# A change to a kernel

A Trainium2 kernel in Tile for eight cores. Each change is traced through the code before it is run; then its result is given, and at the end why.

## The inputs

From the reference program:

~~~python
D_MODEL = 1024
BATCH = 1
SEQ = 2048
DEPTH = 2
EPS = 1e-6
D_LRU = 384
LRU_HEADS = 6
LRU_HEAD_DIM = D_LRU // LRU_HEADS
CONV_WIDTH = 4
LRU_C = 8.0
MLA_HEADS = 6
QK_NOPE_DIM = 64
QK_ROPE_DIM = 32
V_HEAD_DIM = 64
D_MLA = MLA_HEADS * V_HEAD_DIM
Q_LORA_RANK = 384
KV_LORA_RANK = 256
ROPE_BASE = 10000.0
Q_BLOCK = 128
POOL_WINDOWS = (2, 4, 8, 16)
POOL_GROUP_DIM = 64
D_POOL = POOL_GROUP_DIM * len(POOL_WINDOWS)
D_MIX = D_LRU + D_MLA + D_POOL
IN_SIZES = (D_LRU, D_LRU, Q_LORA_RANK, KV_LORA_RANK, QK_ROPE_DIM, D_MLA, D_POOL, D_POOL)
D_IN = sum(IN_SIZES)
kernel_name = "hybrid_lru_mla_pool_trunk"
_drawn_inputs = setup_float32
def setup_float32(seed: int = 0) -> dict:
    key = jax.random.key(0)
    ks = jax.random.split(key, 20)
    def nrm(k, shape, scale):
        return scale * jax.random.normal(k, shape, jnp.float32)
    u = jax.random.uniform(ks[9], (DEPTH, D_LRU), jnp.float32, minval=0.9, maxval=0.999)
    s = u ** (1.0 / LRU_C)
    lru_lambda = jnp.log(s) - jnp.log1p(-s)
    return {
        "x": nrm(ks[0], (BATCH, SEQ, D_MODEL), 1.0),
        "norm_g": 1.0 + nrm(ks[1], (DEPTH, D_MODEL), 0.02),
        "w_in": nrm(ks[2], (DEPTH, D_MODEL, D_IN), D_MODEL ** -0.5),
        "conv_w": nrm(ks[3], (DEPTH, CONV_WIDTH, D_LRU), CONV_WIDTH ** -0.5),
        "conv_b": nrm(ks[4], (DEPTH, D_LRU), 0.01),
        "w_rg": nrm(ks[5], (DEPTH, LRU_HEADS, LRU_HEAD_DIM, LRU_HEAD_DIM), LRU_HEAD_DIM ** -0.5),
        "b_rg": nrm(ks[6], (DEPTH, D_LRU), 0.01),
        "w_ig": nrm(ks[7], (DEPTH, LRU_HEADS, LRU_HEAD_DIM, LRU_HEAD_DIM), LRU_HEAD_DIM ** -0.5),
        "b_ig": nrm(ks[8], (DEPTH, D_LRU), 0.01),
        "lru_lambda": lru_lambda,
        "q_norm_g": 1.0 + nrm(ks[10], (DEPTH, Q_LORA_RANK), 0.02),
        "w_uq": nrm(ks[11], (DEPTH, Q_LORA_RANK, MLA_HEADS * (QK_NOPE_DIM + QK_ROPE_DIM)), Q_LORA_RANK ** -0.5),
        "kv_norm_g": 1.0 + nrm(ks[12], (DEPTH, KV_LORA_RANK), 0.02),
        "w_ukv": nrm(ks[13], (DEPTH, KV_LORA_RANK, MLA_HEADS * (QK_NOPE_DIM + V_HEAD_DIM)), KV_LORA_RANK ** -0.5),
        "w_pool": nrm(ks[14], (DEPTH, len(POOL_WINDOWS), POOL_GROUP_DIM, POOL_GROUP_DIM), POOL_GROUP_DIM ** -0.5),
        "pool_scale": 1.0 + nrm(ks[15], (DEPTH, D_POOL), 0.1),
        "w_out": nrm(ks[16], (DEPTH, D_MIX, D_MODEL), D_MIX ** -0.5),
        "final_norm_g": 1.0 + nrm(ks[17], (D_MODEL,), 0.02),
    }
def setup_float32(seed=0):
    import zlib
    import numpy as np
    out = dict(_drawn_inputs(seed))
    spreads = {}
    factors = {'norm_g': 3.911,
     'b_rg': 8.0,
     'b_ig': 8.0,
     'q_norm_g': 8.0,
     'kv_norm_g': 8.0,
     'final_norm_g': 2.876}
    for name, (base, spread) in spreads.items():
        noise = np.random.default_rng([zlib.crc32(name.encode()), seed]).standard_normal(out[name].shape)
        drawn = base * np.exp(spread * noise) if base else spread * noise
        out[name] = __import__('jax').numpy.asarray(drawn.astype(out[name].dtype))
    for name, factor in factors.items():
        out[name] = (out[name] * factor).astype(out[name].dtype)
    return out
def setup_inputs():
    return {k: jnp.asarray(v).astype(jnp.bfloat16) for k, v in setup_float32(0).items()}
~~~

## The kernel

This version passes the check below. Lines that stand in the diff are not repeated here, as marked.

~~~python
# ... lines 1 to 6 stand in the diff
R32 = mybir.dt.float32r
ALU = mybir.AluOpType
AF = mybir.ActivationFunctionType
AX = mybir.AxisListType
G8 = [list(range(8))]
EPS = 1e-6
NEG = -1.0e30
SC = 96.0 ** -0.5
def input_shard_spec():
    return {"x": (None, ("core_a", "core_b", "hbm"), None)}
def _tables():
    pos = np.arange(2048, dtype=np.float64)
    inv = 10000.0 ** (-np.arange(0, 32, 2, dtype=np.float64) / 32)
    ang = inv[:, None] * pos[None, :]
    c, s = np.cos(ang), np.sin(ang)
    trig = np.concatenate([c, c, s, s], 0).astype(np.float32)
    rl, r = np.divmod(np.arange(128), 32)
    rk, kap = np.divmod(np.arange(1024), 256)
    d1 = (256 * (rk[None, :] - rl[:, None]) + kap[None, :] - r[:, None]).astype(np.float32)
    hh, rr = np.divmod(np.arange(64), 32)
    d2 = (128 * hh[None, :] + np.arange(128)[:, None] - rr[None, :]).astype(np.float32)
    thr = np.tile(32.0 * np.arange(8, dtype=np.float32)[None, :], (128, 1))
    ic = np.zeros((128, 2, 2048), np.float32)
    for g, w in enumerate((2, 4, 8, 16)):
        ic[64 * (g % 2):64 * (g % 2) + 64, g // 2, :] = 1.0 / np.minimum(np.arange(1, 2049), w)
    misc = np.concatenate([np.eye(128, dtype=np.float32), thr, d2], 1)
    return trig, d1, ic, misc, np.ones((1, 12288), np.float16)
def kernel(tc, ins, outs):
    nc = tc.nc
    out = outs[0]
    trig_d, d1_d, ic_d, misc_d, ones_d = [nc.inline_tensor(t, name="ctab%d" % i) for i, t in enumerate(_tables())]
    pid = nc.partition_id()
    V, A, T, P, SY = nc.vector, nc.scalar, nc.tensor, nc.gpsimd, nc.sync
    with (
        tc.sbuf_pool(name="const", bufs=1) as cp,
        tc.sbuf_pool(name="wts", bufs=1) as wp,
        tc.sbuf_pool(name="act", bufs=1) as ap,
        tc.sbuf_pool(name="dbl", bufs=2) as dp,
        tc.psum_pool(name="ps", bufs=2) as pp,
        tc.manual_schedule(),
    ):
        def psA(shape, dt=F32, name="psA"):
            return pp.tile(shape, dt, name=name, tag="A")
        def psB(shape, dt=F32, name="psB"):
            return pp.tile(shape, dt, name=name, tag="B")
        def psC(shape, dt=F32, name="psC"):
            return pp.tile(shape, dt, name=name, tag="C")
        def load_g(src, nm):
            g = cp.tile([128, 1024], BF, name=nm, tag="gbc")
            A.dma_start(out=g[:], in_=src.broadcast_to([128, 1024]))
            return g
        def w_tiles(l):
            w = {}
            w["r"] = wp.tile([128, 8, 704], R32, name="wr%d" % l, tag="wr")
            w["in"] = wp.tile([128, 8, 1664], BF, name="win%d" % l, tag="win")
            w["ukv"] = wp.tile([128, 2, 2, 6, 64], R32, name="ukv%d" % l, tag="ukv")
            w["uqa"] = wp.tile([128, 3, 6, 128], R32, name="uqa%d" % l, tag="uqa")
            for nm, nt in (("rg", 3), ("ig", 3), ("pl", 2)):
                w[nm] = wp.tile([128, nt, 128], BF, name="%s%d" % (nm, l), tag=nm)
            return w
        def win_src(l):
            return ins["w_in"][l].rearrange("(k p) n -> p k n", p=128)
        def load_win(w, l):
            src = win_src(l)
            SY.dma_start(out=w["in"][:, :, 0:384], in_=src[:, :, 0:384])
            SY.dma_start(out=w["in"][:, :, 1152:1664], in_=src[:, :, 1824:2336])
            SY.dma_start(out=w["in"][:, :, 384:768], in_=src[:, :, 384:768])
            SY.dma_start(out=w["in"][:, :, 768:1152], in_=src[:, :, 1440:1824])
        def load_bd(w, l):
            for nm, key in (("rg", "w_rg"), ("ig", "w_ig"), ("pl", "w_pool")):
                v = ins[key][l].rearrange("(t two) i j -> two i t j", two=2)
                SY.dma_start(out=w[nm][0:64, :, 0:64], in_=v[0])
                SY.dma_start(out=w[nm][64:128, :, 64:128], in_=v[1])
        def rot_r(w, e):
            e.tensor_scalar(w["r"][:, :, 288:304], w["r"][:, :, 272:288], -1.0, None, op0=ALU.mult)
            e.tensor_copy(w["r"][:, :, 304:320], w["r"][:, :, 256:272])
        def rot_q(w, e):
            u = w["uqa"]
            for k in range(3):
                e.tensor_scalar(u[:, k, :, 96:112], u[:, k, :, 80:96], -1.0, None, op0=ALU.mult)
                e.tensor_copy(u[:, k, :, 112:128], u[:, k, :, 64:80])
        W = w_tiles(0)
        xb = ap.tile([128, 2, 1024], BF, name="xb", tag="PB1")
        stg = cp.tile([128, 12288], BF, name="stg", tag="Kg")
        s_ckv = stg[:, 0:2304].rearrange("p (k n) -> p k n", k=8)
        s_cq = stg[:, 2304:5376].rearrange("p (k n) -> p k n", k=8)
        s_ukv = stg[:, 5376:6912].rearrange("p (k n) -> p k n", k=2)
        s_uq = stg[:, 6912:8640].rearrange("p (k n) -> p k n", k=3)
        misc = cp.tile([128, 200], F32, name="misc")
# ... lines 96 to 110 stand in the diff
        SY.dma_start(out=s_uq, in_=ins["w_uq"][0].rearrange("(k p) n -> p k n", p=128))
        load_win(W, 0)
        for nm in ("rg", "ig", "pl"):
            P.memset(W[nm][:], 0.0)
        load_bd(W, 0)
        d1 = stg[:, 10240:12288].bitcast(F32)
        SY.dma_start(out=d1, in_=d1_d[:, :])
        ic = cp.tile([128, 2, 256], F32, name="ic")
        P.dma_start(out=ic[:], in_=ic_d[:, :, bass.ds(pid * 256, 256)])
        wo = wp.tile([128, 8, 1024], BF, name="wo0", tag="wo")
        SY.dma_start(out=wo[:], in_=ins["w_out"][0].rearrange("(k p) n -> p k n", p=128))
        epsc = cp.tile([128, 1], F32, name="epsc")
        V.memset(epsc[:], EPS)
        onesr = cp.tile([128, 128], R32, name="onesr")
        onesf = ap.tile([128, 128], F32, name="onesf", tag="skv")
        V.memset(onesf[:], 1.0)
        V.tensor_copy(onesr[:], onesf[:])
        ident = cp.tile([128, 128], BF, name="ident")
        identr = cp.tile([128, 128], R32, name="identr")
        ident16 = cp.tile([128, 128], H16, name="ident16")
        V.tensor_copy(identr[:], misc[:, 0:128])
        V.tensor_copy(ident[:], misc[:, 0:128])
        V.tensor_copy(ident16[:], misc[:, 0:128])
        xres = cp.tile([128, 2, 1024], F32, name="xres")
        Vg = cp.tile([128, 8, 2, 390], H16, name="Vg")
        Vs = cp.tile([128, 2, 6, 65], H16, name="Vs")
        P.memset(Vs[:, :, :, 64:65], 2.0)
        halo = cp.tile([128, 9, 40], F32, name="halo")
        P.memset(halo[:, 0:1, :], 0.0)
        Hc = cp.tile([128, 3, 9], F32, name="Hc")
        P.memset(Hc[:, :, 0:1], 0.0)
        hs = ap.tile([128, 40], F32, name="hs")
        P.memset(hs[:, 39:40], 0.0)
        def rsq(dst, src, n, tmp):
            A.activation(tmp, src, AF.Ln, scale=1.0 / n, bias=epsc[:, 0:1])
            A.activation(dst, tmp, AF.Exp, scale=-0.5)
        def norm_scale(src, hf, dst_dt, nm, tg, pool):
            junk = ap.tile([128, 1024], BF, name="junk", tag="junk")
            st = dp.tile([128, 4], F32, name="st")
            A.activation(junk[:], src, AF.Square, accum_out=st[:, 0:1])
            rsq(st[:, 2:3], st[:, 0:1], 1024, st[:, 1:2])
            o = pool.tile([128, 1024], dst_dt, name=nm, tag=tg)
            V.scalar_tensor_tensor(o[:], src, st[:, 2:3], gl[:], op0=ALU.mult, op1=ALU.mult)
            return o
        pvT = cp.tile([128, 3, 32], F32, name="pvT")
        def vec(j, l, t):
            return pvT[:, t, (8 + 2 * j + l):(8 + 2 * j + l) + 1]
        sp4 = cp.tile([128, 3, 2], F32, name="sp4")
        sp8 = cp.tile([128, 3, 2], F32, name="sp8")
        hb = cp.tile([128, 3, 4], F32, name="hb")
        hps = cp.tile([128, 3, 2], F32, name="hps")
        mask1 = cp.tile([128, 1024], BF, name="mask1")
        mask2 = cp.tile([128, 2, 32], BF, name="mask2")
        def setup_vec():
            for t in range(3):
                q = psC([128, 128], BF)
                T.transpose(q[:], pv[:, 128 * t:128 * t + 128], ident[:])
                V.tensor_copy(pvT[:, t, :], q[:, 0:32])
        def setup_rest():
            lam = pvT[:, :, 14:16]
            nl = cp.tile([128, 3, 2], F32, name="nl")
            rl_ = cp.tile([128, 3, 2], F32, name="rl_")
            V.tensor_scalar(rl_[:], lam, -1.0, 0.0, op0=ALU.mult, op1=ALU.max)
            V.scalar_tensor_tensor(nl[:], rl_[:], 2.0, lam, op0=ALU.mult, op1=ALU.add)
            A.activation(nl[:], nl[:], AF.Exp, scale=-1.0)
            A.activation(nl[:], nl[:], AF.Ln, bias=1.0)
            V.tensor_tensor(rl_[:], rl_[:], nl[:], op=ALU.add)
            V.tensor_scalar(sp4[:], rl_[:], -4.0, None, op0=ALU.mult)
            V.tensor_scalar(sp8[:], rl_[:], -8.0, None, op0=ALU.mult)
            V.tensor_scalar(hb[:], pvT[:, :, 10:14], 0.5, None, op0=ALU.mult)
            V.tensor_scalar(hps[:], pvT[:, :, 20:22], 0.5, None, op0=ALU.mult)
            thr = cp.tile([128, 1], F32, name="thr")
            V.tensor_copy(thr[:], misc[:, 128:136][:, bass.ds(pid, 1)])
            V.tensor_scalar(mask1[:], d1, thr[:, 0:1], NEG, op0=ALU.is_gt, op1=ALU.mult)
            V.tensor_scalar(mask2[:].rearrange("p a b -> p (a b)"), misc[:, 136:200], thr[:, 0:1], NEG, op0=ALU.is_gt, op1=ALU.mult)
        xns = {}
        def out_mm(po_, hf, ks, first, last):
            for i, k in enumerate(ks):
                for n in range(2):
                    T.matmul(po_[:, 512 * n:512 * n + 512], yy[:, k, 128 * hf:128 * hf + 128], wo[:, k, 512 * n:512 * n + 512], start=(first and i == 0), stop=(last and i == len(ks) - 1))
        Kg = None
        for l in range(2):
            win, wr = W["in"], W["r"]
            hT = ap.tile([128, 8, 256], H16, name="hT", tag="hTy")
            hr = ap.tile([128, 8, 256], R32, name="hr", tag="T8")
            def front(hf):
                xn = xns[hf]
                for kk in range(2):
                    q = (psB if kk == 0 else psC)([128, 4, 128], R32)
                    for k in range(4):
                        T.transpose(q[:, k, :], xn[:, 128 * (4 * kk + k):128 * (4 * kk + k + 1)], identr[:])
                    hv = hr[:, 4 * kk:4 * kk + 4, 128 * hf:128 * hf + 128]
                    (V.tensor_copy if kk == 0 else A.copy)(hv, q[:])
                    P.tensor_copy(hT[:, 4 * kk:4 * kk + 4, 128 * hf:128 * hf + 128], hv)
                if l == 0 and hf == 0:
                    V.tensor_copy(wr[:, :, 0:288], s_ckv)
                    rot_r(W, V)
                    A.copy(wr[:, :, 320:704], s_cq)
            def projr(dst, off, c0, n):
                for k in range(8):
                    T.matmul(dst, wr[:, k, off:off + 128], hr[:, k, c0:c0 + n], start=(k == 0), stop=(k == 7))
            if l == 0:
# ... lines 213 to 219 stand in the diff
                for k in range(3):
                    P.tensor_copy(W["uqa"][:, k, :, 0:96], s_uq[:, k].rearrange("p (h d) -> p h d", d=96))
                rot_q(W, P)
                front(1)
                pkv = psB([128, 2, 256])
                pkr = psC([128, 256])
                pcq = psA([128, 3, 256])
                for hf in range(2):
                    P.tensor_copy(xres[:, hf, :], xb[:, hf, :])
# ... lines 229 to 234 stand in the diff
                pkr = psC([128, 256])
                pcq = psA([128, 3, 256])
                for t in range(2):
                    projr(pkv[:, t, 0:128], 128 * t, 0, 128)
                projr(pkr[:, 0:128], 192, 0, 128)
                for t in range(3):
                    projr(pcq[:, t, 0:128], 320 + 128 * t, 0, 128)
                front(1)
# ... lines 243 to 270 stand in the diff
            LA = ap.tile([128, 2048], F32, name="LA", tag="PB0")
            LB = ap.tile([128, 1536], F32, name="LB", tag="PB1")
# ... lines 273 to 283 stand in the diff
                    T.matmul(pk[:], W["ukv"][:, k, 0, 2 * hp:2 * hp + 2, :].rearrange("p h d -> p (h d)"), ckn[:, k, :], start=(k == 0), stop=(k == 1))
                A.copy(Ks[0:64, 2 * hp, :], pk[0:64, :])
                V.tensor_copy(Ks[0:64, 2 * hp + 1, :], pk[64:128, :])
            for hf in range(2):
                pvv = psC([128, 6, 64])
                for k in range(2):
                    T.matmul(pvv[:], ckn[:, k, 128 * hf:128 * hf + 128], W["ukv"][:, k, 1], start=(k == 0), stop=(k == 1))
                (V.tensor_copy if hf == 0 else A.copy)(Vs[:, hf, :, 0:64], pvv[:])
            if l == 0:
                Kg = cp.tile([97, 8, 6, 256], H16, name="Kg", tag="Kg")
                setup_rest()
                SY.dma_start(out=Kg[96:97].rearrange("p a b c -> p (a b c)"), in_=ones_d[:, :])
            with tc.collective(replica_groups=G8, shared_outs=[Kg[0:96], Vg[:]], sems=2, stream="kv") as cc:
                i1 = cc.remote_dma_broadcast_einops(Kg[0:96].rearrange("p r h t -> p r (h t)"), Ks[:].rearrange("p h t -> p (h t)"), remote_sem=cc.sems[0], repeat="R p f -> S p R f")
# ... lines 298 to 326 stand in the diff
                for j in range(2):
                    for k in range(3):
                        T.matmul(pq[:, j, :], W["uqa"][:, k, 2 * hp + j, :], cqg[:, k, :], start=(k == 0), stop=(k == 2))
                for j in range(2):
                    A.copy(qs[0:64, :, 2 * hp + j, :], pq[0:64, j, :].rearrange("p (s r) -> p s r", r=32))
                qrt = ap.tile([128, 2, 256], F32, name="qrt", tag="PBx")
                V.tensor_tensor(qrt[64:128], pq[64:128], trig[64:128, :].unsqueeze(1).broadcast_to([64, 2, 256]), op=ALU.mult)
                for j in range(2):
                    V.tensor_tensor(qs[64:96, :, 2 * hp + j, :], qrt[64:96, j, :].rearrange("p (s r) -> p s r", r=32), qrt[96:128, j, :].rearrange("p (s r) -> p s r", r=32), op=ALU.add)
            qr = ap.tile([96, 8, 6, 32], H16, name="qr")
# ... lines 337 to 377 stand in the diff
            cs = ap.tile([128, 6], F32, name="cs")
            V.tensor_scalar(sth[:], sth[:], 256.0, None, op0=ALU.add)
            V.tensor_tensor(sth[:], sth[:], sp4[:, :, l], op=ALU.mult)
            A.activation(cs[:, 0:3], sth[:], AF.Exp)
            for t in range(3):
                V.tensor_tensor_scan(hl[:, t, :], al[:, t, :], thi[:, t, :], 0.0, op0=ALU.mult, op1=ALU.add)
            V.tensor_copy(cs[:, 3:6], hl[:, :, 255])
            q2 = ap.tile([97, 6, 256], H16, name="q2", tag="Ks")
            V.tensor_copy(q2[0:96].rearrange("p h (a b) -> p h a b", b=32), qr[:].rearrange("p a h b -> p h a b"))
            P.tensor_copy(zce[:, :, 0:15], halo[:, bass.ds(pid, 1), 9:39].rearrange("p o (a b) -> p (o a) b", b=15))
            s2 = ap.tile([128, 2, 270], F32, name="s2", tag="qs")
            P.tensor_tensor(s2[:], zce[:, :, 1:271], zce[:, :, 0:270], op=ALU.add)
            s4 = ap.tile([128, 2, 268], F32, name="s4", tag="PBx")
            P.tensor_tensor(s4[:], s2[:, :, 2:270], s2[:, :, 0:268], op=ALU.add)
            s8 = ap.tile([128, 264], F32, name="s8", tag="tmpk")
            P.tensor_tensor(s8[:], s4[:, 1, 4:268], s4[:, 1, 0:264], op=ALU.add)
            s16 = ap.tile([128, 256], F32, name="s16", tag="skv")
            P.tensor_tensor(s16[64:128, :], s8[64:128, 8:264], s8[64:128, 0:256], op=ALU.add)
            P.tensor_tensor(pm[0:64, 0, :], s2[0:64, 0, 14:270], ic[0:64, 0, :], op=ALU.mult)
            P.tensor_tensor(pm[64:128, 0, :], s4[64:128, 0, 12:268], ic[64:128, 0, :], op=ALU.mult)
            P.tensor_tensor(pm[0:64, 1, :], s8[0:64, 8:264], ic[0:64, 1, :], op=ALU.mult)
            P.tensor_tensor(pm[64:128, 1, :], s16[64:128, :], ic[64:128, 1, :], op=ALU.mult)
            pb = ap.tile([128, 2, 256], H16, name="pb", tag="ckn")
            P.tensor_tensor(pb[:], pm, zce[:, :, 15:271], op=ALU.subtract)
            cg = ap.tile([128, 8, 6], F32, name="cg")
            with tc.collective(replica_groups=G8, shared_outs=[cg[:]], sems=1, stream="lru") as cc:
                i1 = cc.remote_dma_broadcast_einops(cg[:], cs[:], remote_sem=cc.sems[0], repeat="R p f -> S p R f")
                cc.wait_inc(cc.sems[0], i1, acquire=[cg[:]])
            yy = ap.tile([128, 8, 256], H16, name="y", tag="hTy")
            def lru_tail():
                for t in range(3):
                    V.tensor_tensor_scan(Hc[:, t, 1:9], cg[:, :, t], cg[:, :, 3 + t], 0.0, op0=ALU.mult, op1=ALU.add)
                hin = ap.tile([128, 3], F32, name="hin")
                V.tensor_copy(hin[:].unsqueeze(2), Hc[:, :, bass.ds(pid, 1)])
                for t in range(3):
                    V.tensor_tensor_scan(hl[:, t, :], al[:, t, :], thi[:, t, :], hin[:, t:t + 1], op0=ALU.mult, op1=ALU.add)
                V.scalar_tensor_tensor(yy[:, 0:3, :], hl, 0.25, sga[:], op0=ALU.mult, op1=ALU.mult)
            def pool_tail():
                ppl = psB([128, 2, 256])
                for t in range(2):
                    T.matmul(ppl[:, t, :], W["pl"][:, t, :], pb[:, t, :], start=True, stop=True)
                for t in range(2):
                    V.scalar_tensor_tensor(yy[:, 6 + t, :], ppl[:, t, :], hps[:, t, l:l + 1], sgc[:, t, :], op0=ALU.mult, op1=ALU.mult)
            osb = ap.tile([128, 3, 8, 32], H16, name="osb", tag="ckn")
            orc = ap.tile([128, 3, 8, 32], H16, name="orc")
            mx = ap.tile([128, 6, 2], H16, name="mx")
            m3 = ap.tile([128, 6, 4], F32, name="m3")
            def s1(h, c):
                s = psA([128, 1024])
                hf = 0 if c == 0 else 1
                r0 = 4 if c == 2 else 0
                for b in range(2):
                    T.matmul(s[:, 512 * b:512 * b + 512], q2[0:96, h, 128 * hf:128 * hf + 128], Kg[0:96, r0 + 2 * b:r0 + 2 * b + 2, h, :], start=True, stop=True)
                if c == 1:
                    V.tensor_reduce(m3[:, h, 1:2], s[:], axis=AX.X, op=ALU.max)
                else:
                    jk = ap.tile([128, 1024], BF, name="jk", tag="junk")
                    V.tensor_tensor_reduce(jk[:], s[:], mask1[:], op0=ALU.add, op1=ALU.max, scale=1.0, scalar=NEG, accum_out=m3[:, h, c:c + 1])
                if c == 0:
                    V.tensor_copy(mx[:, h, 0:1], m3[:, h, 0:1])
                if c == 2:
                    V.tensor_tensor(mx[:, h, 1:2], m3[:, h, 1:2], m3[:, h, 2:3], op=ALU.max)
            def mt(h):
                pm_ = psB([128, 256])
                for hf in range(2):
                    T.matmul(pm_[96:97, 128 * hf:128 * hf + 128], mx[:, h, hf:hf + 1], ident[:], start=True, stop=True)
                A.activation(q2[96:97, h, :], pm_[96:97, :], AF.Copy, scale=-1.0)
            def s2_(h, r):
                w_ = 256 - 32 * r
                s = psB([128, 2, w_])
                for hh in range(2):
                    T.matmul(s[:, hh, :], Kg[:, r, h, 128 * hh:128 * hh + 128], q2[:, h, 32 * r:256], start=(hh == 0), stop=False)
                T.matmul(s[:, :, 0:32], ident[:], mask2[:], start=False, stop=True)
                A.activation(Pb[h % 2][:, 2 * r:2 * r + 2, 32 * r:256], s[:], AF.Exp, scale=SC)
            def pv_(h, po):
                for hf in range(2):
                    nb = 8 if hf == 0 else 16
                    for b in range(nb):
                        T.matmul(po[:, hf, h % 2, :], Pb[h % 2][:, b, 128 * hf:128 * hf + 128], Vg[:, b // 2, b % 2, 65 * h:65 * h + 65], start=(b == 0), stop=(b == nb - 1))
            def fin_pair(hp, po):
                rl = dp.tile([128, 2, 2, 1], F32, name="rl")
                V.reciprocal(rl[:], po[:, :, :, 64:65])
                on = dp.tile([128, 2, 2, 64], H16, name="on")
                V.tensor_tensor(on[:], po[:, :, :, 0:64], rl[:].broadcast_to([128, 2, 2, 64]), op=ALU.mult)
                return on
            def send_pair(hp, on):
                pt = psB([128, 2, 128], H16)
                for hf in range(2):
                    T.transpose(pt[:, hf, :], on[:, hf].rearrange("p a b -> p (a b)"), ident16[:])
                A.copy(osb[:, hp].rearrange("p a b -> p (a b)"), pt[:].rearrange("p a b -> p (a b)"))
                with tc.collective(replica_groups=G8, shared_outs=[orc[:, hp]], sems=1, stream="o%d" % hp) as cc:
                    i1 = cc.remote_dma_broadcast_einops(orc[:, hp], osb[:, hp], remote_sem=cc.sems[0], rearrange="R p S f -> S p R f")
# ... lines 470 to 480 stand in the diff
                    P.memset(Pb[i][:, 2 * r:2 * r + 2, (0 if r < 4 else 128):32 * r], 0.0)
            if l == 0:
                Wn = w_tiles(1)
                for nm in ("rg", "ig", "pl"):
                    P.memset(Wn[nm][:], 0.0)
                src1 = win_src(1)
                P.dma_start(out=Wn["r"][:, :, 0:288], in_=src1[:, :, 1152:1440])
                P.dma_start(out=Wn["r"][:, :, 320:704], in_=src1[:, :, 768:1152])
                us = ins["w_ukv"][1].rearrange("(k p) (h two d) -> p k two h d", p=128, two=2, d=64)
                for k in range(2):
                    for tw in range(2):
                        P.dma_start(out=Wn["ukv"][:, k, tw], in_=us[:, k, tw])
                us = ins["w_uq"][1].rearrange("(k p) (h d) -> p k h d", p=128, d=96)
                for k in range(3):
                    P.dma_start(out=Wn["uqa"][:, k, :, 0:96], in_=us[:, k])
                load_win(Wn, 1)
                load_bd(Wn, 1)
                gl = load_g(ins["norm_g"][1:2, :], "g1")
                rot_r(Wn, P)
                rot_q(Wn, P)
            else:
                gl = load_g(ins["final_norm_g"][:].unsqueeze(0), "gf")
            for c in range(3):
                s1(1, c)
            po = None
            ons = {}
            for h in range(6):
                if h + 1 < 6:
                    mt(h + 1)
                for r in range(8):
                    s2_(h, r)
                    if r in (0, 3, 6) and h + 2 < 6:
                        s1(h + 2, r // 3)
                if h >= 1:
                    hp_ = (h - 1) // 2
                    if h % 2 == 1:
                        po = psC([128, 2, 2, 65])
                    pv_(h - 1, po)
                    if h % 2 == 0:
                        ons[hp_] = fin_pair(hp_, po)
                if h % 2 == 1 and h >= 3:
                    send_pair((h - 3) // 2, ons[(h - 3) // 2])
            pv_(5, po)
            on2 = fin_pair(2, po)
            for hp in range(2):
                recv_pair(hp)
            pos = [psA([128, 1024]), None]
            out_mm(pos[0], 0, (0, 1, 2, 6, 7, 3), True, False)
            send_pair(2, on2)
            out_mm(pos[0], 0, (4,), False, False)
            pos[1] = psA([128, 1024])
            out_mm(pos[1], 1, (0, 1, 2, 6), True, False)
            recv_pair(2)
            xsrc = [xres[:, hf, :] for hf in range(2)]
            out_mm(pos[0], 0, (5,), False, True)
            V.tensor_tensor(xres[:, 0, :], pos[0][:], xsrc[0], op=ALU.add)
            out_mm(pos[1], 1, (7, 3, 4, 5), False, True)
            if l == 0:
                xns[0] = norm_scale(xres[:, 0, :], 0, R32, "xn", "xn", dp)
                V.tensor_tensor(xres[:, 1, :], pos[1][:], xsrc[1], op=ALU.add)
                xns[1] = norm_scale(xres[:, 1, :], 1, R32, "xn", "xn", dp)
                W = Wn
                wo = wp.tile([128, 8, 1024], BF, name="wo1", tag="wo")
                SY.dma_start(out=wo[:], in_=ins["w_out"][1].rearrange("(k p) n -> p k n", p=128))
        fin = [wp.tile([128, 8, 1024], BF, name="fin%d" % i, tag=("win", "wr")[i]) for i in range(2)]
        ov = out[0].rearrange("(r a p) d -> a p r d", a=2, p=128)
        for hf in range(2):
            if hf == 1:
# ... lines 549 to 555 stand in the diff
~~~

## The check

Each version is built for the chip and then run in the instruction-level simulator with its race detector on. The run must end, and the outputs must be finite and agree with the reference within bounds. A version can fail by a data race, a semaphore race, a deadlock, NaN or inf, wrong values, a read of memory that it has not written, or a refusal by the build. The simulator fills memory that was never written with NaN and refuses most reads of bytes that still belong to an earlier tile. Tile gives a tile its slot at its first write; tiles of one tag take their slots in the order in which the code first writes them, while other ready work may be reordered; a deadlock over slots is found when the kernel is built.

## Change 1, to the kernel above

~~~diff
--- before.py
+++ after.py
@@ -1,6 +1,7 @@
 import numpy as np
 import concourse.bass as bass
 from concourse import mybir
+from concourse.replica_groups import get_cc_xor_peer_info
 F32 = mybir.dt.float32
 BF = mybir.dt.bfloat16
 H16 = mybir.dt.float16
@@ -96,15 +97,16 @@
         trig = cp.tile([128, 256], F32, name="trig")
         pv = ap.tile([128, 384], BF, name="pv", tag="qs")
         src0 = win_src(0)
+        V.memset(pv[:], 0.0)
+        A.preload_act_table_set("natural_log_exp_and_others")
         SY.dma_start(out=xb[:, 0, :], in_=ins["x"][0, 0:128, :])
         gl = load_g(ins["norm_g"][0:1, :], "g0")
         SY.dma_start(out=xb[:, 1, :], in_=ins["x"][0, 128:256, :])
         A.dma_start(out=misc[:], in_=misc_d[:, :])
         SY.dma_start(out=s_ckv, in_=src0[:, :, 1152:1440])
-        V.memset(pv[:], 0.0)
-        P.dma_start(out=pv[0:8, :], in_=ins["conv_w"].rearrange("l k d -> (l k) d"))
+        A.dma_start(out=pv[0:8, :], in_=ins["conv_w"].rearrange("l k d -> (l k) d"))
         for j, (nm, n) in enumerate((("conv_b", 384), ("b_rg", 384), ("b_ig", 384), ("lru_lambda", 384), ("q_norm_g", 384), ("kv_norm_g", 256), ("pool_scale", 256))):
-            P.dma_start(out=pv[8 + 2 * j:10 + 2 * j, 0:n], in_=ins[nm][:, :])
+            A.dma_start(out=pv[8 + 2 * j:10 + 2 * j, 0:n], in_=ins[nm][:, :])
         SY.dma_start(out=s_cq, in_=src0[:, :, 768:1152])
         P.dma_start(out=trig[64:128, :], in_=trig_d[:, bass.ds(pid * 256, 256)])
         SY.dma_start(out=s_ukv, in_=ins["w_ukv"][0].rearrange("(k p) n -> p k n", p=128))
@@ -213,7 +215,6 @@
                 for hf in range(2):
                     xns[hf] = norm_scale(xb[:, hf, :], hf, R32, "xn", "xn", dp)
                 front(0)
-                setup_vec()
                 for k in range(2):
                     for tw in range(2):
                         P.tensor_copy(W["ukv"][:, k, tw], s_ukv[:, k].rearrange("p (h two d) -> p two h d", two=2, d=64)[:, tw])
@@ -229,6 +230,9 @@
                 for t in range(2):
                     projr(pkv[:, t, :], 128 * t, 0, 256)
                 projr(pkr[:], 192, 0, 256)
+                for t in range(3):
+                    projr(pcq[:, t, :], 320 + 128 * t, 0, 256)
+                setup_vec()
             else:
                 front(0)
                 pkv = psB([128, 2, 256])
@@ -243,28 +247,17 @@
                 for t in range(2):
                     projr(pkv[:, t, 128:256], 128 * t, 128, 128)
                 projr(pkr[:, 128:256], 192, 128, 128)
-            sqk = ap.tile([128, 2, 256], R32, name="sqk", tag="cqg")
+                for t in range(3):
+                    projr(pcq[:, t, 128:256], 320 + 128 * t, 128, 128)
+            sqk = ap.tile([128, 2, 256], R32, name="sqk", tag="PBx")
             A.activation(sqk[:], pkv[:], AF.Square)
+            sqq = ap.tile([128, 3, 256], R32, name="sqq", tag="qs")
+            A.activation(sqq[:], pcq[:], AF.Square)
             Ks = ap.tile([96, 6, 256], H16, name="Ks", tag="Ks")
             krt = ap.tile([128, 256], F32, name="krt")
             V.tensor_tensor(krt[64:128, :], pkr[64:128, :], trig[64:128, :], op=ALU.mult)
             V.tensor_tensor(Ks[64:96, 0, :], krt[64:96, :], krt[96:128, :], op=ALU.add)
             V.tensor_copy(Ks[64:96, 1:6, :], Ks[64:96, 0:1, :].broadcast_to([32, 5, 256]))
-            if l == 0:
-                for t in range(3):
-                    projr(pcq[:, t, :], 320 + 128 * t, 0, 256)
-            else:
-                for t in range(3):
-                    projr(pcq[:, t, 128:256], 320 + 128 * t, 128, 128)
-            pss = psC([128, 256])
-            for t in range(2):
-                T.matmul(pss[:], onesr[:], sqk[:, t, :], start=(t == 0), stop=(t == 1))
-            skv = ap.tile([128, 256], F32, name="skv", tag="skv")
-            tmpk = ap.tile([128, 256], F32, name="tmpk", tag="tmpk")
-            rsq(skv[:], pss[:], 256, tmpk[:])
-            ckn = ap.tile([128, 2, 256], R32, name="ckn", tag="ckn")
-            for t in range(2):
-                V.scalar_tensor_tensor(ckn[:, t, :], pkv[:, t, :], vec(5, l, t), skv[:], op0=ALU.mult, op1=ALU.mult)
             def proj(ps, off):
                 for k in range(8):
                     T.matmul(ps, win[:, k, off:off + 128], hT[:, k, :], start=(k == 0), stop=(k == 7))
@@ -273,11 +266,41 @@
             v3 = lambda a: a.rearrange("p (a b) -> p a b", a=3)
             thr_, thi, pm = v3(LA[:, 0:768]), v3(LA[:, 768:1536]), LA[:, 1536:2048].rearrange("p (a b) -> p a b", a=2)
             al, a2 = v3(LB[:, 0:768]), v3(LB[:, 768:1536])
-            sqq = ap.tile([128, 3, 256], R32, name="sqq", tag="cqg")
-            A.activation(sqq[:], pcq[:], AF.Square)
+            Z = ap.tile([128, 1545], F32, name="Z", tag="T8")
+            zae = v3(Z[:, 0:777])
+            cv = hl = v3(Z[:, 777:1545])
+            zce = ap.tile([128, 2, 271], F32, name="zce")
             pza = psA([128, 3, 256])
             for t in range(3):
                 proj(pza[:, t, :], 128 * t)
+            A.copy(zae[:, :, 3:259], pza[:])
+            pss = psC([128, 256])
+            for t in range(2):
+                T.matmul(pss[:], onesr[:], sqk[:, t, :], start=(t == 0), stop=(t == 1))
+            skv = ap.tile([128, 256], F32, name="skv", tag="skv")
+            tmpk = ap.tile([128, 256], F32, name="tmpk", tag="tmpk")
+            rsq(skv[:], pss[:], 256, tmpk[:])
+            psq = psC([128, 256])
+            for t in range(3):
+                T.matmul(psq[:], onesr[:], sqq[:, t, :], start=(t == 0), stop=(t == 2))
+            sq_ = ap.tile([128, 256], F32, name="sq_", tag="sq_")
+            tmpq = ap.tile([128, 256], F32, name="tmpq", tag="tmpk")
+            rsq(sq_[:], psq[:], 384, tmpq[:])
+            cqg = ap.tile([128, 3, 256], R32, name="cqg", tag="cqg")
+            for t in range(3):
+                V.scalar_tensor_tensor(cqg[:, t, :], pcq[:, t, :], vec(4, l, t), sq_[:], op0=ALU.mult, op1=ALU.mult)
+            pzc = psB([128, 2, 256])
+            for t in range(2):
+                proj(pzc[:, t, :], 1152 + 128 * t)
+            ckn = ap.tile([128, 2, 256], R32, name="ckn", tag="ckn")
+            for t in range(2):
+                V.scalar_tensor_tensor(ckn[:, t, :], pkv[:, t, :], vec(5, l, t), skv[:], op0=ALU.mult, op1=ALU.mult)
+            A.copy(zce[:, :, 15:271], pzc[:])
+            P.tensor_copy(hs[:, 0:9].rearrange("p (a b) -> p a b", b=3), zae[:, :, 256:259])
+            P.tensor_copy(hs[:, 9:39].rearrange("p (a b) -> p a b", b=15), zce[:, :, 256:271])
+            with tc.collective(replica_groups=G8, shared_outs=[halo[:, 1:9, :]], sems=1, stream="lru") as cc:
+                i1 = cc.remote_dma_broadcast_einops(halo[:, 1:9, :], hs[:], remote_sem=cc.sems[0], repeat="R p f -> S p R f")
+                cc.wait_inc(cc.sems[0], i1, acquire=[halo[:, 1:9, :]])
             for hp in range(3):
                 pk = psB([128, 256])
                 for k in range(2):
@@ -298,29 +321,15 @@
                 i2 = cc.remote_dma_broadcast_einops(Vg[:].rearrange("p r a f -> p r (a f)"), Vs[:].rearrange("p a h d -> p (a h d)"), remote_sem=cc.sems[1], repeat="R p f -> S p R f")
                 cc.wait_inc(cc.sems[0], i1, acquire=[Kg[0:96]])
                 cc.wait_inc(cc.sems[1], i2, acquire=[Vg[:]])
-            psq = psC([128, 256])
-            for t in range(3):
-                T.matmul(psq[:], onesr[:], sqq[:, t, :], start=(t == 0), stop=(t == 2))
-            sq_ = ap.tile([128, 256], F32, name="sq_", tag="skv")
-            tmpq = ap.tile([128, 256], F32, name="tmpq", tag="tmpk")
-            rsq(sq_[:], psq[:], 384, tmpq[:])
-            cqg = ap.tile([128, 3, 256], R32, name="cqg", tag="cqg")
-            for t in range(3):
-                V.scalar_tensor_tensor(cqg[:, t, :], pcq[:, t, :], vec(4, l, t), sq_[:], op0=ALU.mult, op1=ALU.mult)
-            Z = ap.tile([128, 1545], F32, name="Z", tag="T8")
-            zae = v3(Z[:, 0:777])
-            cv = hl = v3(Z[:, 777:1545])
-            zce = ap.tile([128, 2, 271], F32, name="zce")
-            A.copy(zae[:, :, 3:259], pza[:])
-            pzc = psB([128, 2, 256])
-            for t in range(2):
-                proj(pzc[:, t, :], 1152 + 128 * t)
-            A.copy(zce[:, :, 15:271], pzc[:])
-            P.tensor_copy(hs[:, 0:9].rearrange("p (a b) -> p a b", b=3), zae[:, :, 256:259])
-            P.tensor_copy(hs[:, 9:39].rearrange("p (a b) -> p a b", b=15), zce[:, :, 256:271])
-            with tc.collective(replica_groups=G8, shared_outs=[halo[:, 1:9, :]], sems=1, stream="lru") as cc:
-                i1 = cc.remote_dma_broadcast_einops(halo[:, 1:9, :], hs[:], remote_sem=cc.sems[0], repeat="R p f -> S p R f")
-                cc.wait_inc(cc.sems[0], i1, acquire=[halo[:, 1:9, :]])
+            def silu_gate(off, nt, nm):
+                pg = psA([128, nt * 256])
+                for t in range(nt):
+                    proj(pg[:, 256 * t:256 * t + 256], off + 128 * t)
+                th = dp.tile([128, 768], H16, name="thg", tag="xn")
+                A.activation(th[:, 0:nt * 256], pg[:], AF.Tanh, scale=0.5)
+                sg = ap.tile([128, nt, 256], H16, name=nm)
+                V.scalar_tensor_tensor(sg[:].rearrange("p a b -> p (a b)"), th[:, 0:nt * 256], 1.0, pg[:], op0=ALU.add, op1=ALU.mult)
+                return sg
             qs = ap.tile([96, 8, 6, 32], H16, name="qs", tag="qs")
             for hp in range(3):
                 pq = psB([128, 2, 256])
@@ -337,41 +346,34 @@
             with tc.collective(replica_groups=G8, shared_outs=[qr[:]], sems=1, stream="q") as cc:
                 i1 = cc.remote_dma_broadcast_einops(qr[:].rearrange("p r h t -> p r (h t)"), qs[:].rearrange("p s h t -> p s (h t)"), remote_sem=cc.sems[0], rearrange="R p S f -> S p R f")
                 cc.wait_inc(cc.sems[0], i1, acquire=[qr[:]])
-            def silu_gate(off, nt, nm):
-                pg = psA([128, nt * 256])
-                for t in range(nt):
-                    proj(pg[:, 256 * t:256 * t + 256], off + 128 * t)
-                th = dp.tile([128, 768], H16, name="thg", tag="xn")
-                A.activation(th[:, 0:nt * 256], pg[:], AF.Tanh, scale=0.5)
-                sg = ap.tile([128, nt, 256], H16, name=nm)
-                V.scalar_tensor_tensor(sg[:].rearrange("p a b -> p (a b)"), th[:, 0:nt * 256], 1.0, pg[:], op0=ALU.add, op1=ALU.mult)
-                return sg
             sga = silu_gate(384, 3, "sga")
             V.tensor_copy(zae[:, :, 0:3], halo[:, bass.ds(pid, 1), 0:9].rearrange("p o (a b) -> p (o a) b", b=3))
             xa = ap.tile([128, 3, 256], H16, name="xa")
             for t in range(3):
                 V.tensor_scalar(cv[:, t, :], zae[:, t, 0:256], pvT[:, t, 4 * l:4 * l + 1], vec(0, l, t), op0=ALU.mult, op1=ALU.add)
-                for k in range(1, 4):
+            for k in range(1, 4):
+                for t in range(3):
                     V.scalar_tensor_tensor(xa[:, t, :] if k == 3 else cv[:, t, :], zae[:, t, k:k + 256], pvT[:, t, 4 * l + k:4 * l + k + 1], cv[:, t, :], op0=ALU.mult, op1=ALU.add)
+            sth = ap.tile([128, 3], F32, name="sth")
+            pr = psA([128, 3, 256])
+            for t in range(3):
+                T.matmul(pr[:, t, :], W["rg"][:, t, :], xa[:, t, :], start=True, stop=True)
+            for t in range(3):
+                A.activation(thr_[:, t, :], pr[:, t, :], AF.Tanh, scale=0.5, bias=hb[:, t, l:l + 1], accum_out=sth[:, t:t + 1])
+            pi = psA([128, 3, 256])
+            for t in range(3):
+                T.matmul(pi[:, t, :], W["ig"][:, t, :], xa[:, t, :], start=True, stop=True)
+            for t in range(3):
+                A.activation(thi[:, t, :], pi[:, t, :], AF.Tanh, scale=0.5, bias=hb[:, t, 2 + l:3 + l])
+            for t in range(3):
+                A.activation(a2[:, t, :], thr_[:, t, :], AF.Exp, scale=sp8[:, t, l:l + 1], bias=sp8[:, t, l:l + 1])
+            for t in range(3):
+                A.activation(al[:, t, :], thr_[:, t, :], AF.Exp, scale=sp4[:, t, l:l + 1], bias=sp4[:, t, l:l + 1])
             sgb = silu_gate(768, 3, "sgb")
             sgc = silu_gate(1408, 2, "sgc")
-            sth = ap.tile([128, 3], F32, name="sth")
-            pr = psA([128, 3, 256])
-            for t in range(3):
-                T.matmul(pr[:, t, :], W["rg"][:, t, :], xa[:, t, :], start=True, stop=True)
-            for t in range(3):
-                A.activation(thr_[:, t, :], pr[:, t, :], AF.Tanh, scale=0.5, bias=hb[:, t, l:l + 1], accum_out=sth[:, t:t + 1])
-            pi = psA([128, 3, 256])
-            for t in range(3):
-                T.matmul(pi[:, t, :], W["ig"][:, t, :], xa[:, t, :], start=True, stop=True)
-            for t in range(3):
-                A.activation(thi[:, t, :], pi[:, t, :], AF.Tanh, scale=0.5, bias=hb[:, t, 2 + l:3 + l])
-            for t in range(3):
-                A.activation(a2[:, t, :], thr_[:, t, :], AF.Exp, scale=sp8[:, t, l:l + 1], bias=sp8[:, t, l:l + 1])
-            for t in range(3):
-                A.activation(al[:, t, :], thr_[:, t, :], AF.Exp, scale=sp4[:, t, l:l + 1], bias=sp4[:, t, l:l + 1])
             V.tensor_scalar(a2, a2, 1.0, -1e-18, op0=ALU.subtract, op1=ALU.min)
             V.scalar_tensor_tensor(thi, thi, 1.0, xa[:], op0=ALU.add, op1=ALU.mult)
+            A.preload_act_table_set("natural_log_exp_and_others")
             A.activation(a2, a2, AF.Ln, scale=-1.0)
             A.activation(a2, a2, AF.Exp, scale=0.5)
             V.tensor_tensor(thi, thi, a2, op=ALU.mult)
@@ -470,11 +472,11 @@
                     cc.wait_inc(cc.sems[0], i1, acquire=[orc[:, hp]])
             def recv_pair(hp):
                 V.tensor_tensor(yy[:, 3 + hp, :], orc[:, hp].rearrange("p s r -> p (s r)"), sgb[:, hp, :], op=ALU.mult)
+            pool_tail()
+            lru_tail()
             for c in range(3):
                 s1(0, c)
             mt(0)
-            lru_tail()
-            pool_tail()
             Pb = [ap.tile([128, 16, 256], H16, name="Pb%d" % i, tag="PB%d" % i) for i in range(2)]
             for i in range(2):
                 for r in (1, 2, 3, 5, 6, 7):
@@ -549,7 +551,14 @@
                 V.tensor_tensor(xres[:, 1, :], pos[1][:], xsrc[1], op=ALU.add)
             fo = norm_scale(xres[:, hf, :], hf, BF, "fo", "xn", dp)
             with tc.collective(replica_groups=G8, shared_outs=[fin[hf][:]], sems=1, stream="fin%d" % hf) as cc:
-                i1 = cc.remote_dma_broadcast_einops(fin[hf][:], fo[:], remote_sem=cc.sems[0], repeat="R p f -> S p R f")
-                cc.wait_inc(cc.sems[0], i1, acquire=[fin[hf][:]])
-            for r in range(0, 8, 4):
-                SY.dma_start(out=ov[hf, :, r:r + 4, :], in_=fin[hf][:, r:r + 4, :])
+                for arm in tc.SwitchCoreId([mybir.EngineType.Pool], n=128):
+                    rank = arm.logical % 8
+                    if rank == 0:
+                        cc.wait_entry_barrier(synchronizes=[fin[hf][:]])
+                        cc.wait_inc(cc.sems[0], 80, acquire=[fin[hf][:]])
+                    else:
+                        peer = get_cc_xor_peer_info(arm.logical, rank)
+                        cc.remote_dma(fin[hf][:, rank, :], fo[:], remote_sem=cc.sems[0], pid=peer.peer_pid, routing_id=peer.peer_routing_id, dma_engine_mask=peer.peer_dma_mask)
+            SY.dma_start(out=ov[hf, :, 0, :], in_=fo[:])
+            SY.dma_start(out=ov[hf, :, 1:4, :], in_=fin[hf][:, 1:4, :])
+            SY.dma_start(out=ov[hf, :, 4:8, :], in_=fin[hf][:, 4:8, :])
~~~

### Trace

1. Hunks, in order.
 - An import of `get_cc_xor_peer_info` is added.
 - `V.memset(pv)` moves up, an activation table preload is added, and the `pv` loads move from `P` to `A`.
 - `setup_vec()` (three tag-C PSUM tiles) moves behind the `pcq` products.
 - `sqk` moves to tag PBx, `sqq` to tag qs, and `sq_` to a new tag `sq_`.
 - `Z`, `zce`, `psq`, `cqg`, `pzc` and the halo collective move ahead of the `pk` loop.
 - `silu_gate` moves, the convolution loops are interchanged, and `sgb`/`sgc` come after the gates. A second preload is added.
 - `pool_tail` and `lru_tail` go before `s1(0, c)`.
 - The last broadcast becomes seven sends to rank 0 with a wait of 80, and the stores are split.

2. `pv`: the memset covers all rows and columns, and the eight `A.dma_start` loads overwrite rows 0 to 21. Queue order does not matter, because Tile orders the overlapping writes by dependency. A DMA from ACT is legal here, since `pv` and its sources are BF and there is no cast. The 256-column loads leave zeros behind them.

3. Can `setup_vec` starve on tag C, which has two slots? In layer 0 the tiles are `front(0)` C1, `front(1)` C2, `pkr` C3, then transposes C4, C5 and C6. `pkr` stays live until `krt`, which V issues after the three copies. C4 takes the slot that C2 left. If slots strictly rotated, C5 would need C3's slot, while `krt` stands behind C5's copy on V, and that would be a cycle. Tile allocates from a free pool, however. `V.tensor_copy(pvT[:, t, :], q[:, 0:32])` frees C4, so C5 and then C6 reuse that slot.

4. Is `pvT` ready before use? Its first reader is now `cqg` with `vec(4, l, t)`, after `setup_vec`. `ckn`, the convolution and `setup_rest` come later still. The names are written in time.

5. Shared tags.
 - qs: `pv` (768 B), `sqq` (3072), `qs` (3072), `s2` (2160). `sqq` is first written after the `pv` transposes, and its last read is the `psq` product, before `qs`.
 - PBx: `sqk` (2048), three `qrt`, `s4` (2144). `sqk` ends at `pss`.
 - tmpk: `tmpk`, `tmpq`, `s8` follow each other.
 - T8: `Z` is first written by `A.copy(zae...)`, after every `projr` has been coded. The `pcq` products come before that point, so `hr` can be released.

6. PSUM tags A and B. A holds `pcq` and `pza`. `pza` is copied out at once, and `pcq` is last read by `cqg`, before `sga` needs a slot. B holds `pkv` and `pzc`. `ckn` frees `pkv`, and its input comes from `pss`, issued before `pzc`. In layer 1 `front(1)` takes the second B slot and returns it. Even a `pzc` that waited for `pkv` would wait only on work already issued. No ring forms.

7. Space: one new 1024 B tag, so the total is needed. Bytes per partition, rounded to 32:
 - const: 58688. Its largest parts are Kg 24576, Vg 12480, xres 8192, g 2048, ic 2048 and mask1 2048.
 - wts: 22528 + 26624 + 6144 + 9216 + 2048 + 16384 = 82944.
 - act: PB0 and PB1 16384, T8 8192, hTy 4096, four of 3072 (qs, cqg, Ks, qr), and the rest with `sq_`: 61248.
 - dbl: xn 8192 plus 1152 = 9344.

 The sum is 212224. The Trainium skill's SBUF page leaves about 208 KiB after the descriptor scratch. That is about 600 bytes to spare, so it fits narrowly.

8. Halo collective: `hs` is filled from `zae[:, :, 256:259]` and `zce[:, :, 256:271]` after both A copies. The columns `zae[:, :, 0:3]` and `zce[:, :, 0:15]` are still filled from `halo` later, before the convolution and pool sums read them. Every core sends before it waits, and the "lru" sends keep their order, halo before `cg`.

9. Convolution: for k = 1, 2, 3 each `t` updates only `cv[:, t, :]`, and k = 3 writes `xa`. Interchange keeps the arithmetic order per `t`. `sgb` and `sgc` read `hT` before `yy` first writes tag hTy in `pool_tail`. `pool_tail` reads `pb`, and `lru_tail` reads `cg`, `al` and `thi`, all written above, and `Pb` takes PB0 and PB1 after them. The preloads do not alter data. That the named set holds both Ln and Exp agrees with the ScalarE page.

10. The final gather: `peer` is the logical id xor `rank`, so rank r reaches rank 0 of its group (5 xor 5 = 0). Sender r writes `fin[hf][:, r, :]` on rank 0, with r from 1 to 7, in disjoint rows. Slot 0 is never written and never read: the first store reads `fo`, the others read 1:4 and 4:8. Together they cover all eight row groups on rank 0.

11. Is 80 the full count? Seven sends at 16 would make 112, and the DMA page says an intermediate value does not tell which bytes landed. Each send carries `peer.peer_dma_mask`, so its engine count can be below 16. Three full masks and four half masks give 48 + 32 = 80. The helper's masks are not printed, so this stays open, though 80 is consistent with per-peer masks.

12. Does a sender wait until rank 0 has given up `win`? Only rank 0's arm calls `cc.wait_entry_barrier`. The arm that sends nothing names the barrier, which suits a `remote_dma` that takes it itself. The printed lines do not show this, and the Trainium skill does not say.

13. Ranks 1 to 7 run the same stores, but nothing is received into their `fin`, so they copy unwritten bytes to their own `out`. If every core's output or reads count, that is a stale read. Rank 0's copy is complete, and the printed lines do not show which cores' outputs are compared.

14. Weighing: the local reordering closes everywhere, with the tag C reuse closed by the free pool and space closed by about 600 bytes. The riskiest new access is the final gather, closed on rank 0 by `cc.wait_inc(cc.sems[0], 80, acquire=[fin[hf][:]])` provided the masks sum to 80. The strongest rival is the unwritten `fin` read on the other ranks. The forecast is a narrow pass.

Verdict before the run: it passes the check (chance of passing: 60 in 100).

### Result

The version read memory that it had not written, or went out of bounds.

~~~text
concourse.bass_interp.WorkerFailure: Worker process crashed during simulation: 2 (exit code 1), 3 (exit code 1), 4 (exit code 1), 5 (exit code 1), 7 (exit code 1), 8 (exit code 1)
Worker 2 raised RuntimeError: Attempt to read data for sbuf tensor fin0_2376 (id: 192) accessed memory that's potentially conflicting with
- win1_703 (line 62, id: 98)
(The other workers' errors are in this exception's `raised`, and on stderr.)
~~~

## Trying a fix

Step 13 found this fault. Worker 2, a rank other than 0, read `fin0_2376`, which had received no rows, so its bytes still belonged to `win1_703`, the earlier tile of tag "win". The unconditional stores of `fin` must run only where the seven sends arrive, on rank 0.

~~~diff
--- before.py
+++ after.py
@@ -560,5 +560,7 @@
                         peer = get_cc_xor_peer_info(arm.logical, rank)
                         cc.remote_dma(fin[hf][:, rank, :], fo[:], remote_sem=cc.sems[0], pid=peer.peer_pid, routing_id=peer.peer_routing_id, dma_engine_mask=peer.peer_dma_mask)
-            SY.dma_start(out=ov[hf, :, 0, :], in_=fo[:])
-            SY.dma_start(out=ov[hf, :, 1:4, :], in_=fin[hf][:, 1:4, :])
-            SY.dma_start(out=ov[hf, :, 4:8, :], in_=fin[hf][:, 4:8, :])
+            for arm in tc.SwitchCoreId([mybir.EngineType.Pool], n=128):
+                if arm.logical % 8 == 0:
+                    P.dma_start(out=ov[hf, :, 0, :], in_=fo[:])
+                    P.dma_start(out=ov[hf, :, 1:4, :], in_=fin[hf][:, 1:4, :])
+                    P.dma_start(out=ov[hf, :, 4:8, :], in_=fin[hf][:, 4:8, :])
~~~

Ranks 1 to 7 no longer read `fin`, while rank 0 reads rows 1 to 7 behind the count of 80. The stores move to Pool because the switch covers that engine, and they need no cast. No space is added. The open risks are outputs left unwritten on seven ranks, if those are compared, the unprinted masks behind 80, and the switch with arms that do nothing. Chance of passing: 62 in 100.

The patched version passed the check.

The run confirms the repair, though not on a chip: the switch compiles with arms that do nothing, and the check passes without stores on ranks 1 to 7. It cures the fault. "must run only where the seven sends arrive" goes too far: locally written rows would also do, and the `fo` store needed no move. All three stores leave SY for Pool, where on rank 0 they may hold back the second half's gather. No run tested each moved store alone.

## Why change 1 failed

The rule comes from the check's text: most reads of bytes that still belong to an earlier tile are refused. Before the change the broadcast filled all eight rows of `fin[hf]` on every core, so the stores after it were safe everywhere. After the gather, the join only makes a store wait for a count; it puts no data there. On a chip, not run, the stale copy would likely leave rank 0's result intact, while ranks 1 to 7 would store stale rows in their own `out`.

The trace in hindsight. Step 13 reached the place: "they copy unwritten bytes to their own `out`". It then made the fault depend on "which cores' outputs are compared", and step 14 forecast "a narrow pass". That was the error. The check fails on the read itself, whatever is compared later. The tag `("win", "wr")[i]` showed that an earlier tile owns the bytes. Step 10's coverage argument was for rank 0 only, as it said.

Step 8's "sends before it waits" holds, though `cc.wait_inc` only declares a count, for which later accesses to `acquire` wait. Step 6's "work already issued" is wrong as stated: `ckn`, the last reader of `pkv`, is coded after the `pzc` products. This did no harm, because `pzc` takes the other B slot, which `front(1)` has returned.

The space sum in step 7 recounts to 212224, about 600 bytes under the limit. The questions of steps 11 and 12 are not shown as faults: the patched version keeps the 80 and the same barrier call. Its stores stand in rank 0's arm, so the read of step 13 is gone.

To carry over. When a broadcast to all cores becomes a gather to one, check every later read of the destination that a non-receiving core runs, inside an arm or after the join. The simulator refuses the read itself, even if that core's output is never compared.
